# A change to a kernel

A Trainium2 kernel in raw Bass. Each change is traced through the code before it is run; then its result is given, and at the end why.

## The inputs

From the reference program:

~~~python
D_MODEL = 2048
BATCH = 1
SEQ = 256
DEPTH = 1
MEM_LEN = 256
MEM_HEADS = 4
MEM_HEAD_DIM = D_MODEL // MEM_HEADS
SC_W = D_MODEL // 4
SC_K = 3
RW_HEAD_DIM = 64
RW_W = D_MODEL // 4
RW_HEADS = RW_W // RW_HEAD_DIM
RW_LORA_W = 96
RW_LORA_A = 96
RW_LORA_G = 256
RW_DECAY_SCALE = math.exp(-0.5)
RW_LN_EPS = 64e-5
RET_HEADS = 4
RET_DK = 128
RET_DV = 2 * RET_DK
RET_CHUNK = 128
RET_LN_EPS = 1e-5
NSA_HEADS = 8
NSA_KV_HEADS = 2
NSA_DH = 64
NSA_GROUP = NSA_HEADS // NSA_KV_HEADS
CMP_LEN = 32
CMP_STRIDE = 16
CMP_HIDDEN = 256
SEL_BLOCK = 64
SEL_TOP = 16
WINDOW = 512
Q_BLOCK = 128
FFN_DIM = 5632
FFN_K = 3
ROPE_THETA = 10000.0
EPS = 1e-6
N_BRANCH = 4
SC_SIZES = (SC_W, SC_W, SC_W)
RW_SIZES = (RW_W, RW_W, RW_W, RW_LORA_W, RW_LORA_A, RW_LORA_G)
RET_SIZES = (RET_HEADS * RET_DK, RET_HEADS * RET_DK, RET_HEADS * RET_DV, RET_HEADS * RET_DV)
NSA_SIZES = (NSA_HEADS * NSA_DH,) + (NSA_KV_HEADS * NSA_DH,) * 6 + (NSA_HEADS * 3,)
GATE_SIZES = (D_MODEL,) * N_BRANCH
~~~

The reference program's inputs, by name, type and shape:

~~~text
x: float32 [1, 256, 2048]
mem: float32 [1, 256, 2048]
positions: int32 [1, 256]
ln_mix_pre: float32 [1, 2048]
ln_mix_post: float32 [1, 2048]
ln_mem_q: float32 [1, 2048]
ln_mem_kv: float32 [1, 2048]
ln_mem_post: float32 [1, 2048]
ln_ffn_pre: float32 [1, 2048]
ln_ffn_post: float32 [1, 2048]
w_in: float32 [1, 2048, 16088]
sc_conv: float32 [1, 3, 512]
rw_mu: float32 [1, 1984]
rw_w0: float32 [1, 512]
rw_w2: float32 [1, 96, 512]
rw_a0: float32 [1, 512]
rw_a2: float32 [1, 96, 512]
rw_g2: float32 [1, 256, 512]
rw_k_k: float32 [1, 512]
rw_k_a: float32 [1, 512]
rw_r_k: float32 [1, 8, 64]
rw_lnx_g: float32 [1, 512]
rw_lnx_b: float32 [1, 512]
nsa_cmp_pos: float32 [1, 2, 32, 64]
nsa_cmp_w1: float32 [1, 2, 2048, 256]
nsa_cmp_w2: float32 [1, 2, 256, 64]
w_branch: float32 [1, 2560, 2048]
w_out: float32 [1, 2048, 2048]
mem_wq: float32 [1, 2048, 2048]
mem_wkv: float32 [1, 2048, 4096]
mem_wo: float32 [1, 2048, 2048]
ffn_w_up: float32 [1, 2048, 11264]
ffn_conv_w: float32 [1, 3, 11264]
ffn_conv_b: float32 [1, 11264]
ffn_w_down: float32 [1, 5632, 2048]
~~~

## The kernel

This version passes the check below. Parts that the changes do not touch are left out, as marked.

~~~python
import math
from contextlib import ExitStack
import numpy as np
import concourse.bass as bass
from concourse import mybir
D = 2048
T = 256
P = 128
KT = D // P
MEM_HEADS, MEM_DH = 4, 512
RW_TILES, RW_CH = 4, 64
NCH = T // RW_CH
# ... lines 13 to 23 left out
def constant_columns():
# ... lines 25 to 27 left out
    cols["ident"] = np.eye(P)
# ... lines 29 to 95 left out
M_WOUT = M_LOOP + 6 * (KT - G0_TILES)
M_MK = M_WOUT + KT
M_MV = M_MK + KT
M_WQ = M_MV + KT
# ... lines 100 to 103 left out
R_WOUT = 2 + 4 * (KT - G0_TILES)
R_OFF = M_WOUT - R_WOUT
PAIR_STEP = 4
R_DOWN = M_DOWN - R_OFF
def program(nc, A, const_dram, decay_dram, const_at, out):
# ... lines 109 to 112 left out
    with ctx:
        def sb(name, shape, dt=f32):
            return ctx.enter_context(nc.sbuf_tensor(name, shape, dt))
        sems = {}
        def sem(name):
            if name not in sems:
                sems[name] = ctx.enter_context(nc.semaphore(name))
            return sems[name]
# ... lines 121 to 128 left out
        def part(a, *dims, dt=f32):
            placed[0] += 1
            t = nc.alloc_sbuf_tensor_at(f"part{placed[0]}", [P, math.prod(dims)], dt, offset=region_at + 4 * a)
            names = "abcdef"[:len(dims)]
            return t[:, :].rearrange(f"p ({' '.join(names)}) -> p {' '.join(names)}", **dict(zip(names, dims)))
        def partr(a, *dims):
            return part(a, *dims, dt=mybir.dt.float32r)
        raw = part(0, 2, 2, 8, P)
        wsplit = [partr(8192, 2, 8, P), partr(10240, 2, 8, P), partr(4096, 2, 8, P), partr(6144, 2, 8, P)]
        H = partr(12288, KT, 2 * T)
        trig = part(20480, 2, 2, T)
        cross = part(21504, 2, T)
        gsig = part(22016, T)
        arena = part(22272, 27600)
        def cc(name):
            a, n = const_at[name]
            return cst[:, a:a + n]
# ... lines 146 to 151 left out
        bank = ctx.enter_context(nc.psum_tensor("bank", [P, 2, 512], f32))
        big = bank[:, :, 0:T]
        sm = ctx.enter_context(nc.psum_tensor("sm", [P, 6, 512], f32))
# ... lines 155 to 157 left out
        posf, posi = slab(23056, 256), part(A0 + 23312, T, dt=i32)
# ... lines 159 to 210 left out
        oc, osq = slab(8208, 2048, T), slab(10256, 2048, T)
        rstd4 = slab(2048, 1024, T)
        obr_rw, obr_nsa = s4(Yc), slab(4112, 1024, T)
        g0 = slab(23056, 1024 * G0_TILES).rearrange("p (k j t) -> p k j t", k=G0_TILES, t=T)
        memn = part(12288, KT, T)
        memK = memn
        mtmp = part(20480, 4, T)
        gts = part(28416, 2, 4, T)
        res = part(16384, KT, T)
        sq = part(20480, 2, T)
        pmT = part(20480, 2, 2, T)
        ub = part(20480, 2, 2, T)
        acc = part(22016, T)
        bcross = part(48400, 2, 2, T)
        X1 = partr(22272, KT, 2 * T)
        yD = part(22272, KT, T)
        merged = part(30480, KT, T)
# ... lines 228 to 234 stand in the diff
        gA, gB = partr(12288, 8, 2 * T), partr(30464, FT - 8, 2 * T)
        rawu, gtmp = part(48896, 2, T), part(49408, T)
        def bc(ap, n):
            return ap.unsqueeze(1).to_broadcast([ap.shape[0], n, ap.shape[1]])
        def bl(ap, n):
            return ap.unsqueeze(2).to_broadcast([ap.shape[0], ap.shape[1], n])
        for name in ["chunk_out"] + [f"half_loaded{i}" for i in range(4)]:
            sem(name)
        block = ctx.enter_context(nc.Block())
        @block.sync
        def _(sp):
            sp.dma_start(xT, A["xT"]).then_inc(sem("x_loaded"), 16)
            sp.dma_start(posi[:, :], A["positions"].to_broadcast([P, T])).then_inc(sem("pos_loaded"), 16)
            hl, split = [sem(f"half_loaded{i}") for i in range(4)], sem("lo_done")
            def load(m, w, at):
                cols = w.shape[1]
                first = cols // 2 if cols == 8 * P else 8 * P
# ... lines 252 to 281 left out
            for j in range(KT):
                load(M_WOUT + j, A["w_out"][j], one)
                if j == 1:
                    sp.wait_ge(sem("half_used"), 2 * (M_WOUT - 3) + 2)
# ... lines 286 to 289 left out
            for j in range(KT):
                load(M_MK + j, A["w_mk"][j], one)
            for base, name, count in ((M_MV, "w_mv", 4), (M_WQ, "w_q", 4), (M_WO, "w_o", 4), (M_UP, "w_up", 22),
# ... lines 293 to 299 left out
        def _(pe):
            outd, half_used, lo_done = sem("chunk_out"), sem("half_used"), sem("lo_done")
            def tokens(n):
                for s in range(2):
                    b = bank[:, n % 2, s * T:(s + 1) * T]
                    for h in range(2):
                        w = wsplit[(2 * n + h) % 4]
                        if s == 0:
                            pe.wait_ge(lo_done, 2 * n + h + 1)
                        for k in range(8):
                            pe.matmul(b, H[:, 8 * h + k, s * P:(s + 1) * P], w[:, :, k, :],
                                      start=h == 0 and k == 0, stop=False, skip_group_check=True)
                        for k in range(8):
                            mm = pe.matmul(b[:, 0:P], H[:, 8 * h + k, T + s * P:T + (s + 1) * P], w[:, 0, k, :],
                                           start=False, stop=h == 1 and k == 7, skip_group_check=True)
                        if s == 1:
                            mm.then_inc(half_used, 1)
            def mix_half(n, h):
# ... lines 318 to 326 left out
                b = bank[:, n % 2, :]
                w = wsplit[(2 * n + h) % 4]
                pe.wait_ge(sem("hi_done"), 2 * n + h + 1)
                for term in ("high", "low") if h == 0 else ("low", "high"):
                    if term == "low":
                        pe.wait_ge(lo_done, 2 * n + h + 1)
                    for k in range(8):
# ... lines 334 to 336 left out
                        if term == "high":
                            dst, x = (b[:, 0:60], blk2[:, :, c:c + 30]) if what == "cmp" else (b, H[:, 8 * h + k, :])
                            mm = pe.matmul(dst, w[:, 0, k, :], x, start=h == 0 and k == 0, stop=h == 1 and k == 7,
                                           skip_group_check=True)
                        else:
                            dst, x = (b[:, 30:60], blk2[:, 0, c:c + 30]) if what == "cmp" \
                                else (b[:, T:2 * T], H[:, 8 * h + k, 0:T])
                            mm = pe.matmul(dst, w[:, 1, k, :], x, start=False, stop=False, skip_group_check=True)
                mm.then_inc(half_used, 1)
# ... lines 346 to 350 left out
            def sumsq(src, need, first, done, tiles=KT):
                for k in range(tiles):
                    if k % 4 == 0:
                        pe.wait_ge(sem(need), first + k // 4)
                    mm = pe.matmul(sm[:, 5, 0:T], cc("ones128"), src[:, k, :], start=k == 0, stop=k == tiles - 1)
# ... lines 356 to 369 left out
            eye = lambda r: cst[r, const_at["ident"][0] + r.start:const_at["ident"][0] + r.stop]
            lv = sem("rw_level")
            def rw_lora():
                pe.wait_ge(sem("lora_loaded"), 16 * 3)
                pe.wait_ge(sem("rw_lora_in"), 2)
                for s in range(2):
                    mm = pe.matmul(sm[:, 5, 256 + s * 24:256 + s * 24 + 24], gsig[96:120, s * P:(s + 1) * P],
                                   cc("ident")[96:120, 96:120], start=True, stop=True)
# ... lines 378 to 393 left out
            def rw_kk():
                pe.wait_ge(sem("rw_kk_sq"), 1)
                for j in range(2):
                    mm = pe.matmul(sm[:, 2 + j, :], cc("ones64"), tmp[:, j * 512:(j + 1) * 512], start=True, stop=True)
                mm.then_inc(sem("rw_kk_mm"), 1)
            def rw_bonus():
                pe.wait_ge(sem("rw_g_out"), 1)
                pe.wait_ge(sem("rw_rk"), 1)
                for j in range(2):
                    mm = pe.matmul(sm[:, j, :], cc("ones64"), Zr[:, j * 512:(j + 1) * 512], start=True, stop=True)
# ... lines 404 to 468 left out
            def rw_mean():
                pe.wait_ge(sem("rw_y_out"), NCH)
                for j in range(2):
                    mm = pe.matmul(sm[:, j, :], cc("ones64"), Yc[:, j * 512:(j + 1) * 512], start=True, stop=True)
                mm.then_inc(sem("rw_norm_mm"), 1)
            def rw_var():
                pe.wait_ge(sem("rw_ysq"), 1)
                for j in range(2):
                    mm = pe.matmul(sm[:, 2 + j, :], cc("ones64"), Xm[:, j * 512:(j + 1) * 512], start=True, stop=True)
                mm.then_inc(sem("rw_norm_mm"), 1)
            def nsa_dup():
                pe.wait_ge(outd, AT[("kv", 1)] + 1)
                for kv in range(2):
                    for g in range(2):
                        mm = pe.matmul(sm[:, 4 + kv, g * T:(g + 1) * T], cc(f"dup{g}"), kvr[:, kv, :],
                                       start=True, stop=True)
                mm.then_inc(sem("nsa_dup_mm"), 1)
            def nsa_rot_k():
                pe.wait_ge(outd, AT[("kv", 5)] + 1)
                pe.wait_ge(sem("nsa_blk"), 2)
                pe.matmul(sm[:, 4, 0:T], cc("rot64"), kvr[:, 2, :], start=True, stop=True)
                mm = pe.matmul(sm[:, 4, T:2 * T], cc("rot64"), kvr[:, 4, :], start=True, stop=True)
                mm.then_inc(sem("nsa_rope_mm"), 1)
            def nsa_dup_k():
                pe.wait_ge(sem("nsa_k_roped"), 1)
                for b in range(2):
                    for g in range(2):
                        mm = pe.matmul(sm[:, 4 + b, g * T:(g + 1) * T], cc(f"dup{g}"), kvr[:, 2 + 2 * b, :],
                                       start=True, stop=True)
                mm.then_inc(sem("nsa_dupk_mm"), 1)
            def nsa_vtok():
                pe.wait_ge(sem("nsa_kx"), 1)
                for b in range(2):
                    for s in range(2):
                        mm = pe.matmul(sm[:, 4, (2 * b + s) * P:(2 * b + s + 1) * P], kvr[:, 3 + 2 * b, s * P:(s + 1) * P],
                                       cc("ident"), start=True, stop=True)
# ... lines 505 to 518 left out
            def nsa_rot_kc():
                pe.wait_ge(sem("nsa_kc0"), 1)
                pe.matmul(sm[:, 4, 64:94], cc("rot64"), kc0, start=True, stop=True).then_inc(sem("nsa_rope_mm"), 1)
            def nsa_rot_q():
# ... lines 523 to 525 left out
                for j in range(2):
                    mm = pe.matmul(sm[:, 4 + j, :], cc("rot64"), qn[:, 2 * j:2 * j + 2, :], start=True, stop=True)
# ... lines 528 to 535 left out
            def nsa_cmp_T():
                pe.wait_ge(sem("nsa_pcs"), 1)
                for q in range(4):
                    for s in range(2):
                        u = 4 * q + 2 * s
                        mm = pe.matmul(sm[0:64, 4 + q // 2, (q % 2) * T + s * P:(q % 2) * T + s * P + P],
                                       pcs[:, u:u + 2].rearrange("p h c -> p (h c)"), cc("ident"), start=True, stop=True)
# ... lines 543 to 552 left out
            def unit_T(u):
# ... lines 554 to 556 left out
                for h in range(2):
                    pe.matmul(sm[:, 2, h * T:h * T + P], pu[:, h * P:(h + 1) * P], cc("ident"), start=True, stop=True)
                    pe.matmul(sm[:, 2, h * T + P:h * T + T], pu[:, 256 + h * T:256 + h * T + P], cc("ident"),
                              start=True, stop=True)
                    mm = pe.matmul(sm[:, 3, h * P:(h + 1) * P], pu[:, 256 + h * T + P:256 + h * T + T], cc("ident"),
                                   start=True, stop=True)
                mm.then_inc(sem("nsa_T_mm"), 1)
            def unit_pv(u):
# ... lines 565 to 572 left out
                for h in range(2):
                    r = slice(64 * h, 64 * h + 64)
                    pe.matmul(sm[r, 4 + q % 2, 0:T], vtok[:, b, 0, 64 * g:64 * g + 64], pT[:, h * T:(h + 1) * T],
                              start=b == 0, stop=False, skip_group_check=True)
                    mm = pe.matmul(sm[r, 4 + q % 2, P:T], vtok[:, b, 1, 64 * g:64 * g + 64],
                                   pT[:, 512 + h * P:512 + (h + 1) * P], start=False, stop=False,
                                   skip_group_check=True)
                if b == 1:
                    mm = pe.matmul(sm[:, 4 + q % 2, 0:T], vcx[:, g, :], pcT[:, q, :], start=False, stop=True,
                                   skip_group_check=True)
                mm.then_inc(sem("nsa_pv_mm"), 1)
            def ret_rot():
                pe.wait_ge(sem("nsa_o"), 4)
                for j in range(4):
                    mm = pe.matmul(sm[:, j, :], cc("rot128"), rqk[:, 2 * j:2 * j + 2, :], start=True, stop=True)
# ... lines 588 to 603 left out
            def ret_sum(src, need, val, name):
                pe.wait_ge(sem(need), val)
                for h in range(4):
                    for j in range(2):
                        mm = pe.matmul(sm[:, 4 + h // 2, h % 2 * T:h % 2 * T + T], cc("ones128"), src[:, 2 * h + j, :],
# ... lines 609 to 712 left out
            prod_out = sem("prod_out")
            one = lambda k, v: v
            def high_products(m, h, at, x, k0, n, dst, start, stop=False):
                pe.wait_ge(sem("hi_done"), at(2, 2 * m + h + 1))
                w = wsplit[(2 * m + h) % 4]
                for k in range(n):
                    mm = pe.matmul(dst, w[:, 0, k, :], x[:, k0 + k, :], start=start and k == 0,
                                   stop=stop and k == n - 1, skip_group_check=True)
                return mm
            def low_products(m, h, at, x, k0, n, dst, stop):
                pe.wait_ge(lo_done, at(2, 2 * m + h + 1))
                w = wsplit[(2 * m + h) % 4]
                for k in range(n):
                    mm = pe.matmul(dst[:, T:2 * T], w[:, 1, k, :], x[:, k0 + k, 0:T], start=False,
                                   stop=stop and k == n - 1, skip_group_check=True)
                return mm
            def products(m, at, x0, k0, n0, x1, k1, n1, dst, start=True, stop=True, split=None):
# ... lines 730 to 732 left out
                low_products(m, 0, at, x0, k0, n0, dst, False).then_inc(half_used, 1)
# ... lines 734 to 736 left out
                high_products(m, 1, at, x1, k1, n1, dst, False, stop).then_inc(half_used, 1)
            def chunk(m, at, x, split=None):
                pe.wait_ge(prod_out, at(1, m - R_OFF - 1))
                products(m, at, x, 0, 8, x, 8, 8, bank[:, m % 2, :], split=split)
            def branches(m, at, pair, atp):
                for x in range(2):
                    if pair + x >= 2:
                        pe.wait_ge(sem("branch_out"), atp(pair + x - 1))
                    for h in range(2):
                        k0, n = [(8, 4), (12, 4), (0, 8), (16, 4)][2 * x + h]
                        high_products(m + x, h, at, X2, k0, n, sm[:, 2 * x + h, :], True)
                    for h in range(2):
                        k0, n = [(8, 4), (12, 4), (0, 8), (16, 4)][2 * x + h]
                        low_products(m + x, h, at, X2, k0, n, sm[:, 2 * x + h, :], True).then_inc(half_used, 1)
            def loop(base, count, x):
                with pe.Fori(0, count) as i:
                    for j in range(4):
                        chunk(base + j, lambda k, v: i * (4 * k) + v, x)
            def y_norm(step):
                pe.wait_ge(sem("y_acc"), 17 * step + 17)
                pe.matmul(sm[:, 5, 0:T], cc("ones128"), acc, start=True, stop=True).then_inc(sem("norm_mm"), 1)
# ... lines 758 to 761 left out
            def merge(i, tiles):
                at = lambda k, v: i * (12 * k) + v
                for t in range(tiles):
                    for j in range(4):
                        m = M_LOOP + 6 * t + j
                        pe.wait_ge(prod_out, i * 8 + (4 * t + j + 1))
                        products(m, at, H, 0, 8, H, 8, 8, bank[:, j % 2, :])
                    branches(M_LOOP + 6 * t + 4, at, 2 * (G0_TILES + t), lambda v: i * 4 + v)
            with pe.Fori(0, PAIRS) as i:
                merge(i, 2)
            merge(PAIRS, 1)
            for j in range(KT):
                chunk(M_WOUT + j, one, X1, (2, 4) if j == 0 else None)
                if j == 8:
                    sumsq(msq, "quarter_sums", 1, "norm_mm", 4)
            pe.wait_ge(sem("stream_split"), 8)
            for j in range(KT):
                chunk(M_MK + j, one, X2)
                if j == 0:
# ... lines 781 to 802 stand in the diff
                    for k in range(4):
                        mm = pe.matmul(sm[:, h % 2, s * T:(s + 1) * T], qT[:, 4 * h + k, s * P:(s + 1) * P],
                                       memK[:, 4 * h + k, :], start=k == 0, stop=k == 3)
                mm.then_inc(sem("ma_s_mm"), 1)
            def turned(h):
                pe.wait_ge(sem("ma_pn"), h + 1)
                for m in range(2):
                    for s in range(2):
                        mm = pe.matmul(sm[:, 2, m * T + s * P:m * T + (s + 1) * P], pm[:, s, m * P:(m + 1) * P],
                                       cc("ident"), start=True, stop=True)
                mm.then_inc(sem("ma_T_mm"), 1)
            def values(h):
                pe.wait_ge(sem("ma_pT"), h + 1)
                if h:
                    pe.wait_ge(sem("ma_o"), h)
                for k in range(4):
                    for m in range(2):
                        mm = pe.matmul(sm[:, 3 + k // 2, k % 2 * T:k % 2 * T + T],
                                       memV[:, m, (4 * h + k) * P:(4 * h + k + 1) * P], pmT[:, h % 2, m, :],
                                       start=m == 0, stop=m == 1)
# ... lines 823 to 830 stand in the diff
                    scores(j // 4 - 1)
                elif j >= 4 and j % 4 == 3:
                    turned(j // 4 - 1)
            values(2)
            scores(3)
            turned(3)
            values(3)
            pe.wait_ge(sem("ma_o"), 4)
            loop(M_WO, 4, X2)
            y_norm(1)
            chunk(M_UP, one, X1, (14, 16))
            sumsq(msq, "res_sq", 9, "norm_mm")
            for j in range(1, 4):
                chunk(M_UP + j, one, X1)
            loop(M_UP + 4, 21, X1)
            with pe.Fori(0, 8) as i:
                for t in range(2):
                    pe.wait_ge(prod_out, i * 2 + (R_DOWN + t - 1))
                    for j in range(4):
# ... lines 850 to 852 left out
                        products(M_DOWN + 4 * t + j, lambda k, v: i * (8 * k) + v, *first, 8, *second, 3,
                                 bank[:, t, :], j == 0, j == 3)
            y_norm(2)
        @block.scalar
        def _(act):
            outd = sem("chunk_out")
            act.sem_inc(sem("prod_out"), 2)
            act.dma_start(cst[:, :], const_dram).then_inc(sem("consts_loaded"), 16)
            act.dma_start(vec[:, :], A["vec"]).then_inc(sem("consts_loaded"), 16)
            cp, idt = ACT.Copy, ACT.Identity
# ... lines 863 to 869 left out
            half_loaded, half_used = [sem(f"half_loaded{i}") for i in range(4)], sem("half_used")
            one = lambda k, v: v
            def high(m, h, at, n=8):
                act.wait_ge(half_loaded[2 * (m % 2) + h], at(8, 16 * (m // 2 + 1)))
                if m >= 2:
                    act.wait_ge(half_used, at(2, 2 * m + h - 3))
                act.activation(wsplit[(2 * m + h) % 4][:, 0, 0:n, :], raw[:, m % 2, h, 0:n, :], cp)                    .then_inc(sem("hi_done"), 1)
            def width(m, h):
                return (((4, 4), (8, 4))[m % 2])[h] if M_BR <= m < M_LOOP else 8
            high(0, 0, one)
            high(0, 1, one)
            std(1)
            for q in range(4):
                act.wait_ge(sem("h_ready"), q + 1)
                act.activation(H[:, 4 * q:4 * q + 4, 0:T], xT[:, 4 * q:4 * q + 4, :], cp) \
                   .then_inc(sem("hsplit_high"), 1)
            high(1, 0, one)
            def mix_cross(n):
                act.wait_ge(half_used, 2 * n + 2)
                what = MIX[n][0]
                if what == "rv":
                    s = bank[:, n % 2, :].rearrange("p (s l c) -> p s l c", s=2, l=2)[:, :, 1, :]
                    d = cross[:, n % 2, :].rearrange("p (s c) -> p s c", s=2)
                elif what == "cmp":
                    s, d = bank[:, n % 2, 30:60], cross[:, n % 2, 0:30]
                else:
                    s, d = bank[:, n % 2, T:2 * T], cross[:, n % 2, :]
                act.activation(d, s, cp).then_inc(sem("mix_cross"), 1)
            at_half = [0]
            def go(n, h=0):
                while at_half[0] < 2 * n + h:
                    k, z = divmod(at_half[0], 2)
                    at_half[0] += 1
                    if z == 0:
                        high(k + 1, 1, one, width(k + 1, 1))
                    else:
                        high(k + 2, 0, one, width(k + 2, 0))
# ... lines 907 to 910 left out
            def rw_kk():
                act.wait_ge(sem("rw_mixed"), 1)
                for i in range(4):
                    mm = act.activation(s4(kk)[:, i, :], s4(Zk)[:, i, :], cp, scale=vv("rw_k_k", i))
# ... lines 915 to 942 left out
            def rw_gout():
                act.wait_ge(sem("rw_g_mm"), 1)
                act.activation(gl, sm[:, 0:2, :].rearrange("p b t -> p (b t)"), cp).then_inc(sem("rw_g_out"), 1)
            def wide(b, w=64):
                return sm[:, b:b + 2, :].rearrange("p b (g t) -> p (b g) t", t=w)
            def rw_v_out():
                act.wait_ge(sem("rw_s3_mm"), 2)
                act.activation(g16(Vt), wide(2), cp).then_inc(sem("rw_v_out"), 1)
            def rw_c_out():
                act.wait_ge(sem("rw_s4_mm"), 2)
                act.activation(g16(Ct), wide(2), cp).then_inc(sem("rw_s4_out"), 1)
# ... lines 954 to 956 left out
            def rw_rhs_out(c):
                act.wait_ge(sem("rw_rhs_mm"), c + 1)
                act.activation(q2(X0), quad(0, 0), cp).then_inc(sem("rw_rhs_out"), 1)
            def rw_y_out(c):
                act.wait_ge(sem("rw_y_mm"), c + 1)
                for b in range(2):
                    mm = act.activation(g16(Yc).rearrange("p (i c) t -> p i c t", c=4)[:, 2 * b:2 * b + 2, c, :],
                                        sm[:, b, 128:256].rearrange("p (j t) -> p j t", t=64), cp)
# ... lines 965 to 971 left out
            def nsa_kx():
                act.wait_ge(sem("zeroed"), 5)
                act.wait_ge(sem("nsa_dupk_mm"), 1)
                for h in range(2):
                    r = slice(64 * h, 64 * h + 64)
                    for b in range(2):
                        mm = act.activation(kx[r, b, :, h, :], sm[r, 4 + b, :].rearrange("p (g t) -> p g t", g=2), cp)
                mm.then_inc(sem("nsa_kx"), 1)
            def nsa_vt():
                act.wait_ge(sem("nsa_vtok_mm"), 1)
                act.activation(vtok.rearrange("p b s c -> p (b s c)"), sm[:, 4, :], cp).then_inc(sem("nsa_vtok"), 1)
            def nsa_vcx():
                act.wait_ge(sem("zeroed"), 7)
                act.wait_ge(sem("nsa_cmp_mm"), 2)
                for h in range(2):
                    r = slice(32 * h, 32 * h + 32)
                    mm = act.activation(vcx[r, :, 64 * h:64 * h + 64],
                                        sm[r, 5, 0:128].rearrange("p (g t) -> p g t", g=2), cp)
# ... lines 990 to 995 left out
            def blk_high(kv):
                act.wait_ge(sem("nsa_blk"), kv + 1)
                act.activation(blk2[:, 0, 480 * kv:480 * kv + 480], blk[:, kv].rearrange("p i g c -> p (i g c)"), cp) \
# ... lines 999 to 1002 left out
            def nsa_pcT():
                act.wait_ge(sem("nsa_cmpT_mm"), 1)
                act.activation(pcT, sm[0:64, 4:6, :].rearrange("p b (q t) -> p (b q) t", t=T), cp) \
# ... lines 1006 to 1017 left out
            def unit_pT(u):
# ... lines 1019 to 1021 left out
                act.activation(pT[:, 0:512], sm[:, 2, :], cp)
                act.activation(pT[:, 512:768], sm[:, 3, 0:256], cp).then_inc(sem("nsa_pT"), 1)
                if u % 2 == 0 and u:
                    unit_o(u // 2 - 1)
            def unit_o(q):
                act.wait_ge(sem("nsa_pv_mm"), 2 * q + 2)
                act.activation(obr_nsa[:, q, :], sm[:, 4 + q % 2, 0:T], cp).then_inc(sem("nsa_o"), 1)
            def obr_high(src, n, x, name, need):
                act.wait_ge(sem(name), need)
                act.activation(X2[:, x:x + n, 0:T], src, cp).then_inc(sem("obr_high"), 1)
            def ret_o():
                act.wait_ge(sem("ret_mm"), 3)
                act.activation(oc.rearrange("p i t -> p (i t)"), sm[:, 0:4, :].rearrange("p b t -> p (b t)"), cp) \
# ... lines 1035 to 1134 left out
            def cross_out(m, at, b):
                act.wait_ge(half_used, at(2, 2 * m + 2))
                act.activation(cross[:, b, :], bank[:, b, T:2 * T], cp).then_inc(sem("cross_out"), 1)
            def branch_cross(m, at, x):
                act.wait_ge(half_used, at(2, 2 * m + 2))
                act.activation(bcross[:, x], sm[:, 2 * x:2 * x + 2, T:2 * T], cp).then_inc(sem("branch_cross"), 1)
            high(M_BR + 1, 1, one, 4)
            for t in range(G0_TILES):
                for x in range(2):
                    m = M_BR + 2 * t + x
                    high(m + 2, 0, one, width(m + 2, 0))
                    branch_cross(m, one, x)
                    high(m + 2, 1, one, width(m + 2, 1))
                if t == 0:
                    g0_gates(2)
            def merged_high(q):
                act.wait_ge(sem("merged"), 4 * q + 4)
                act.activation(X1[:, 4 * q:4 * q + 4, 0:T], merged[:, 4 * q:4 * q + 4, :], cp) \
                   .then_inc(sem("stream_high"), 1)
            def merge(i, tiles):
                at = lambda k, v: i * (12 * k) + v
                for t in range(tiles):
                    for j in range(6):
                        m = M_LOOP + 6 * t + j
                        high(m + 2, 0, at)
                        if j < 4:
                            cross_out(m, at, j % 2)
                        else:
                            if j == 4:
                                act.wait_ge(sem("prod_out"), i * 8 + (2 + 4 * t + 4))
                                act.activation(gts[:, t], gts[:, t], ACT.Sigmoid).then_inc(sem("gates"), 1)
                            branch_cross(m, at, j - 4)
                        if tiles == 1 and j == 5:
                            merged_high(3)
                        high(m + 2, 1, at)
                        if tiles == 1 and j == 4:
# ... lines 1171 to 1175 left out
            def position(m, at):
                high(m + 2, 0, at)
                cross_out(m, at, m % 2)
                high(m + 2, 1, at)
            for j in range(KT):
                position(M_WOUT + j, one)
# ... lines 1182 to 1190 left out
                elif 10 <= j < 14:
                    q = j - 10
                    act.wait_ge(sem("mem_n"), q + 1)
                    act.activation(X2[:, 4 * q:4 * q + 4, 0:T], memn[:, 4 * q:4 * q + 4, :], cp) \
                       .then_inc(sem("stream_high"), 1)
            for j in range(KT):
                position(M_MK + j, one)
                if j == 1:
                    std(3)
                elif 2 <= j < 6:
                    q = j - 2
                    act.wait_ge(sem("res_ready"), q + 1)
                    act.activation(yT[:, 4 * q:4 * q + 4, :], res[:, 4 * q:4 * q + 4, :], ACT.Square) \
                       .then_inc(sem("res_sq"), 1)
                elif j == 9:
                    std(4)
                elif 11 <= j < 15:
                    q = j - 11
                    act.wait_ge(sem("h_ready"), q + 5)
                    act.activation(X1[:, 4 * q:4 * q + 4, 0:T], yT[:, 4 * q:4 * q + 4, :], cp) \
                       .then_inc(sem("stream_high"), 1)
            def loop(base, count):
# ... lines 1213 to 1222 stand in the diff
                    act.wait_ge(sem("ma_T_mm"), h)
                for s in range(2):
                    mm = act.activation(pm[:, s, :], sm[:, h % 2, s * T:(s + 1) * T], ACT.Exp,
                                        bias=mnb[:, s:s + 1], scale=MEM_DH ** -0.5, accum_out=msum[:, s:s + 1])
                mm.then_inc(sem("ma_p"), 1)
            def turned(h):
                act.wait_ge(sem("ma_T_mm"), h + 1)
                act.activation(pmT[:, h % 2].rearrange("p s t -> p (s t)"), sm[:, 2, :], cp).then_inc(sem("ma_pT"), 1)
            def values_high(h):
# ... lines 1232 to 1245 stand in the diff
                    softmax(j // 4 - 1)
                elif j >= 4 and j % 4 == 3:
                    turned(j // 4 - 1)
            values_high(2)
            softmax(3)
            turned(3)
            values_high(3)
            loop(M_WO, 4)
            std(5)
            for q in range(4):
                act.wait_ge(sem("res_ready"), 4 + q + 1)
                for k in range(4 * q, 4 * q + 4):
                    mm = act.activation(yT[:, k, :], res[:, k, :], cp, scale=vv("ln_ffn_pre", k))
                mm.then_inc(sem("h_ready"), 1)
                act.wait_ge(sem("h_ready"), 9 + q)
                act.activation(X1[:, 4 * q:4 * q + 4, 0:T], yT[:, 4 * q:4 * q + 4, :], cp).then_inc(sem("stream_high"), 1)
                act.activation(msq[:, 4 * q:4 * q + 4, :], res[:, 4 * q:4 * q + 4, :], ACT.Square).then_inc(sem("res_sq"), 1)
            std(6)
            w2, b0 = VEC_AT["ffn_conv_w"][0] + 176, VEC_AT["ffn_conv_b"][0]
            for first, count, g in ((0, 8 // PAIR_STEP, gA), (4, (FT - 8) // PAIR_STEP, gB)):
                with act.Fori(0, count) as i:
                    def inner_high(p):
                        act.wait_ge(sem("ffn_product"), i * PAIR_STEP + (2 * first + p + 1))
                        act.activation(g[:, bass.ds(i * PAIR_STEP + p, 1), 0:T], gtmp.unsqueeze(1), cp) \
                           .then_inc(sem("g_high"), 1)
                    for p in range(PAIR_STEP):
                        for s in range(2):
# ... lines 1273 to 1276 left out
                            high(m + 2, 0, at)
                            if s == 0 and p:
                                inner_high(p - 1)
                            cross_out(m, at, s)
# ... lines 1281 to 1284 left out
                            high(m + 2, 1, at)
# ... lines 1286 to 1289 left out
            def down(i, ahead):
                for t in range(2):
                    for j in range(4):
                        m = M_DOWN + 4 * t + j
                        at = lambda k, v: i * (8 * k) + v
                        if m + 2 < ahead:
                            high(m + 2, 0, at)
                        if j == 3:
                            cross_out(m, at, t)
                        if m + 2 < ahead:
                            high(m + 2, 1, at)
# ... lines 1301 to 1305 left out
        def _(pool):
# ... lines 1307 to 1368 left out
            def y_tile(step, i, n, value, tile):
                pool.wait_ge(sem("prod_out"), value)
# ... lines 1371 to 1376 left out
            for j in range(KT):
                y_tile(0, 0, j, M_WOUT + j - R_OFF + 1, yT[:, j:j + 1, :])
# ... lines 1379 to 1381 left out
            pool.wait_ge(sem("prod_out"), M_WO - R_OFF)
            pool.memset(acc, 0.0).then_inc(sem("y_acc"), 1)
            with pool.Fori(0, 4) as i:
                for j in range(4):
                    y_tile(1, i * 4, j, i * 4 + (M_WO + j - R_OFF + 1), yT[:, bass.ds(i * 4 + j, 1), :])
# ... lines 1387 to 1398 left out
            pool.wait_ge(sem("prod_out"), R_DOWN)
# ... lines 1400 to 1404 left out
        def _(dve):
# ... lines 1406 to 1414 left out
            def inv_std(k):
                dve.wait_ge(sem("norm_mm"), k)
                mark(ts(rstd[:, :], sm[:, 5, 0:T], 1.0 / D, EPS, MUL, ADD), "norm_var", k)
# ... lines 1418 to 1424 left out
            def low(m, h, at, n=8):
                dve.wait_ge(sem("hi_done"), at(2, 2 * m + h + 1))
                w = wsplit[(2 * m + h) % 4]
                tt(w[:, 1, 0:n, :], raw[:, m % 2, h, 0:n, :], w[:, 0, 0:n, :].bitcast(f32), SUB).then_inc(sem("lo_done"), 1)
# ... lines 1429 to 1436 left out
            def evict(n):
                dve.wait_ge(sem("mix_cross"), n + 1)
                what, i = MIX[n]
                rows, s, c = P, bank[:, n % 2, 0:T], cross[:, n % 2, :]
# ... lines 1441 to 1452 left out
                elif what == "cmp":
# ... lines 1454 to 1456 left out
                    s, c = bank[:, n % 2, 0:30], cross[:, n % 2, 0:30]
# ... lines 1458 to 1467 left out
                elif what == "rv":
                    if i == 0:
                        dve.wait_ge(sem("rw_y_mm"), NCH)
                    s = bank[:, n % 2, :].rearrange("p (s l c) -> p s l c", s=2, l=2)[:, :, 0, :]
# ... lines 1472 to 1481 left out
            def go(n, h=0):
                while at_half[0] < 2 * n + h:
                    k, z = divmod(at_half[0], 2)
                    at_half[0] += 1
                    if z == 0:
                        low(k + 1, 1, one, width(k + 1, 1))
                    else:
                        low(k + 2, 0, one, width(k + 2, 0))
# ... lines 1490 to 1496 left out
            low(0, 0, one)
            low(0, 1, one)
# ... lines 1499 to 1507 left out
            low(1, 0, one)
# ... lines 1509 to 1514 left out
            ts(trig[:, 0], bc(posf[:, :], 2), cc("inv_ret"), None, MUL)
            go(2)
            link(ts(trig[:, 1], bc(posf[:, :], 2), cc("inv_nsa"), None, MUL))
# ... lines 1518 to 1586 left out
            def obr_low(src, n, x, need):
                dve.wait_ge(sem("obr_high"), need)
                tt(X2[:, x:x + n, T:2 * T], src, X2[:, x:x + n, 0:T].bitcast(f32), SUB) \
                    .then_inc(sem("obr_split"), 1)
            def masked(dst, src, name):
                return tt(g16(dst), src, bc(cc(name), 16), MUL)
# ... lines 1593 to 1597 left out
            stt(g16(M1), quarter[:, :, 1, :], -1.0, bc(cc("incl"), 16), MUL, MUL)
# ... lines 1599 to 1601 left out
            tt(g16(Xm), bc(cc("eye64"), 16), g16(P1), SUB)
# ... lines 1603 to 1611 left out
            mark(tt(g16(Zm), bc(cc("eye64"), 16), g16(Zm), SUB), "rw_x_ready", 1)
# ... lines 1613 to 1683 left out
            def cmp_arg():
                dve.wait_ge(sem("nsa_cmps_mm"), 1)
                src = sm[:, 4, 0:240].rearrange("p (q s h c) -> p q s h c", q=4, s=2, h=2)
                for s in range(2):
                    for h in range(2):
                        mm = tt(e5[:, :, s, h, :], src[:, :, s, h, :], bc(cc("cmp_neg")[:, 15 * s:15 * s + 15], 4), ADD)
# ... lines 1690 to 1692 left out
            def cmp_p():
                dve.wait_ge(sem("nsa_cmp_e"), 1)
                for s in range(2):
                    for h in range(2):
                        mm = tt(e5[:, :, s, h, :], e5[:, :, s, h, :], bc(cc("cmp_seen")[:, 15 * s:15 * s + 15], 4), MUL)
# ... lines 1698 to 1708 left out
            def unit_max(u):
# ... lines 1710 to 1712 left out
                tt(t0, t0, bc(cc("causal"), 2), ADD)
                link(tt(t1[:, :, P:T], t1[:, :, P:T], bc(cc("causal"), 2), ADD))
# ... lines 1715 to 1854 left out
            def ma_low(h):
                s = slice(4 * h, 4 * h + 4)
                dve.wait_ge(sem("ma_o_high"), h + 1)
                tt(X2[:, s, T:2 * T], sm[:, 3:5, :].rearrange("p b (k t) -> p (b k) t", t=T),
                   X2[:, s, 0:T].bitcast(f32), SUB).then_inc(sem("ma_o"), 1)
            def add_cross(dst, number, b):
                dve.wait_ge(sem("cross_out"), number)
                tt(dst, bank[:, b:b + 1, 0:T], cross[:, b:b + 1, :], ADD).then_inc(sem("prod_out"), 1)
# ... lines 1863 to 1877 left out
            low(M_BR + 1, 1, one, 4)
# ... lines 1879 to 1883 left out
            for t in range(G0_TILES):
                for x in range(2):
                    m = M_BR + 2 * t + x
                    low(m + 2, 0, one, width(m + 2, 0))
                    dve.wait_ge(sem("g0_gates"), t + 1)
                    branch(x, 2 * t + x + 1, g0[:, t], mstep)
                    low(m + 2, 1, one, width(m + 2, 1))
                merge_tile(slice(t, t + 1), t + 1, mstep)
            def merge(i, tiles):
# ... lines 1893 to 1898 left out
                for t in range(tiles):
                    for j in range(6):
                        m = M_LOOP + 6 * t + j
                        low(m + 2, 0, at)
                        if j < 4:
                            add_cross(gts[:, t, j:j + 1, :], i * 8 + (4 * t + j + 1), j % 2)
# ... lines 1905 to 1908 left out
                        if j == 5:
                            tile = G0_TILES + t
                            tile = slice(i * 2 + tile, i * 2 + tile + 1) if tiles == 1 else bass.ds(i * 2 + tile, 1)
                            merge_tile(tile, i * 2 + (G0_TILES + t + 1), lstep)
                            if tiles == 1:
                                low_quarter(X1, merged, 3, "stream_high", 1, "stream_split")
                        low(m + 2, 1, at)
                        if tiles == 1 and j == 4:
                            for q in range(3):
                                low_quarter(X1, merged, q, "stream_high", 1, "stream_split")
                assert merges[0] - before == 3 * tiles
# ... lines 1920 to 1923 left out
            def position(m, at, dst):
                low(m + 2, 0, at)
                add_cross(dst, at(1, m - R_OFF - 1), m % 2)
                low(m + 2, 1, at)
# ... lines 1928 to 1933 left out
            for j in range(KT):
                position(M_WOUT + j, one, yT[:, j:j + 1, :])
                if j == 9:
                    inv_std(2)
                elif 10 <= j < 14:
                    scaled_quarter(memn, memn, j - 10, "ln_mem_kv", "mem_n", j - 9)
                    low_quarter(X2, memn, j - 10, "stream_high", 5, "stream_split")
            for j in range(KT):
                position(M_MK + j, one, memK[:, j:j + 1, :])
                if j == 1:
                    inv_std(3)
                    dve.wait_ge(sem("x_loaded"), 32)
                elif 2 <= j < 6:
                    res_quarter(j - 2, 0, yT, "ln_mix_post")
                elif j == 9:
                    inv_std(4)
                elif 10 <= j < 14:
# ... lines 1951 to 1958 stand in the diff
                        position(base + j, lambda k, v: i * (4 * k) + v, dst[:, bass.ds(i * 4 + j, 1), :])
            def softmax(h):
                dve.wait_ge(sem("ma_s_mm"), h + 1)
                if h:
                    dve.wait_ge(sem("ma_p"), h)
                link(dve.tensor_reduce(mmax, sm[:, h % 2, :].rearrange("p (s t) -> p s t", s=2), AX.X, MAX))
                mark(ts(mnb, mmax, -MEM_DH ** -0.5, None, MUL), "ma_max", h + 1)
                dve.wait_ge(sem("ma_p"), h + 1)
                link(dve.reciprocal(msum, msum))
                mark(tt(pm, pm, bl(msum, T), MUL), "ma_pn", h + 1)
            for j in range(KT):
                position(M_WQ + j, one, qT[:, j:j + 1, :])
                if j >= 8 and j % 4 == 0:
                    ma_low(j // 4 - 2)
                elif j >= 4 and j % 4 == 1:
                    softmax(j // 4 - 1)
            ma_low(2)
# ... lines 1976 to 1986 left out
            for first, rounds, g in ((0, 8 // PAIR_STEP, gA), (4, (FT - 8) // PAIR_STEP, gB)):
                with dve.Fori(0, rounds) as i:
                    for p in range(PAIR_STEP):
                        for s in range(2):
# ... lines 1991 to 1996 left out
                            low(m + 2, 0, at)
                            add_cross(rawu[:, s:s + 1, :], at(1, m - R_OFF - 1), s)
                            dve.wait_ge(sem("prod_out"), at(1, m - R_OFF + 1))
                            tt(r, r, rstd[:, :], MUL).then_inc(sem("ffn_scaled"), 1)
                            low(m + 2, 1, at)
# ... lines 2002 to 2007 left out
            def down(i, ahead):
                for t in range(2):
                    for j in range(4):
                        m = M_DOWN + 4 * t + j
                        at = lambda k, v: i * (8 * k) + v
                        if m + 2 < ahead:
                            low(m + 2, 0, at)
                        if j == 3:
                            tile = slice(2 * i + t, 2 * i + t + 1) if ahead < M_END else bass.ds(i * 2 + t, 1)
                            add_cross(yD[:, tile, :], i * 2 + (R_DOWN + t - 1), t)
                        if m + 2 < ahead:
                            low(m + 2, 1, at)
# ... lines 2020 to 2025 left out
def tiles(w, m=P):
    k = w.shape[0] // P
    return w.reshape(k, P, w.shape[1] // m, m).transpose(2, 1, 0, 3).reshape(w.shape[1] // m, P, k * m)
def columns(v):
    return v.reshape(-1, P).T
def layout(x):
# ... lines 2032 to 2035 left out
    a["xT"] = x["x"][0].T.reshape(KT, P, T).transpose(1, 0, 2)
    a["memT"] = x["mem"][0].T.reshape(KT, P, T).transpose(1, 0, 2)
    a["positions"] = x["positions"]
    a["w_rw"] = np.concatenate([tiles(w_in[:, RW:RW + 1536]), tiles(w_in[:, RW + 1728:RW + 1984])])
    za = np.concatenate([w_in[:, RW + 1632:RW + 1728], w_in[:, NSA + 1280:NSA + 1304], np.zeros((D, 8), np.float32)], 1)
    a["w_zwa"] = np.concatenate([tiles(w_in[:, RW + 1536:RW + 1664]), tiles(za)])
    sc = tiles(w_in[:, :1536])
    a["w_sc"] = sc.reshape(3, 4, P, -1).transpose(1, 0, 2, 3).reshape(12, P, -1)
    a["w_nq"] = tiles(w_in[:, NSA:NSA + 512])
    a["w_kv"] = tiles(w_in[:, NSA + 512:NSA + 1280])
    a["w_rq"] = tiles(w_in[:, RET:RET + 512])
    a["w_rk"] = tiles(w_in[:, RET + 512:RET + 1024])
    a["w_rv"] = tiles(w_in[:, RET + 1024:RET + 2048])
    a["w_rg"] = tiles(w_in[:, RET + 2048:RET + 3072])
    for j in range(4):
        a[f"w_g{j}"] = tiles(w_in[:, GATE + j * D:GATE + (j + 1) * D])
    a["w_brab"] = tiles(x["w_branch"][0][:1024])
    a["w_brcd"] = tiles(x["w_branch"][0][1024:])
    a["w_cmp1"] = np.concatenate([tiles(x["nsa_cmp_w1"][0, k]) for k in range(2)])
    w2 = x["nsa_cmp_w2"][0].reshape(2, 2, P, 64).transpose(2, 0, 1, 3)
    a["w_cmp2"] = np.concatenate([np.concatenate([w2, w2], -1)[:, 0].reshape(P, 2 * P), w2[:, 1].reshape(P, P)], 1)
# ... lines 2057 to 2063 stand in the diff
    mu = x["rw_mu"][0]
    parts = {k: columns(x[k][0]) for k in ("ln_mix_pre", "ln_mix_post", "ln_mem_q", "ln_mem_kv", "ln_mem_post",
                                           "ln_ffn_pre", "ln_ffn_post", "rw_w0", "rw_a0", "rw_k_k", "rw_k_a",
                                           "rw_r_k", "rw_lnx_g", "rw_lnx_b", "sc_conv")}
    parts["rw_mu"] = columns(np.concatenate([mu[:1632], z(32), mu[1632:1728], z(32), mu[1728:]]))
    parts["cmp_pos"] = x["nsa_cmp_pos"][0].reshape(2, 16, P).transpose(2, 0, 1).reshape(P, 32)
    pair = lambda v: v.reshape(-1, 2, FT, P).transpose(3, 0, 2, 1).reshape(P, -1)
    parts["ffn_conv_w"] = pair(x["ffn_conv_w"][0])
    parts["ffn_conv_b"] = pair(x["ffn_conv_b"][0])
    a["vec"] = np.concatenate([parts[n] for n, _ in VEC], 1)
    return {k: np.ascontiguousarray(v) for k, v in a.items()}
def kernel(**inputs):
    import concourse.bacc as bacc
    from concourse.bass_utils import run_bass_kernel_spmd
    arrays = layout({k: np.asarray(v) for k, v in inputs.items()})
    consts, const_at = build_constants()
    arrays["constants"] = consts
# ... lines 2081 to 2088 left out
    return np.ascontiguousarray(y.transpose(2, 1, 0).reshape(1, T, D))
~~~

## The check

Each version is built for the chip and then run in the instruction-level simulator with its race detector on. The run must end, and the outputs must be finite and agree with the reference within bounds. A version can fail by a data race, a semaphore race, a deadlock, NaN or inf, wrong values, a read of memory that it has not written, or a refusal by the build. The simulator fills memory that was never written with NaN and refuses most reads of bytes that still belong to an earlier tile. The race detector takes semaphore waits and drains, with what follows from them, as order. Queue order serves between TensorE's matmuls and transposes, except in the row-tile case below; on another engine it does not order a compute instruction's write after an earlier compute instruction's read, whatever the distance. It also counts as data races, when nothing orders them, two engines on one PSUM bank and 32-partition quadrant, reads included; two matmuls from different row tiles of one tiling mode into one bank and quadrant; and two Pool instructions in which different Q7 cores both read or both write the same 16 partitions, the cores being counted from each operand's start partition. A wait on an engine's compute instruction covers its earlier compute instructions. Most reads of SBUF or PSUM bytes last written under another tensor's name are refused, padding included.

## Change 1, to the kernel above

~~~diff
--- before.py
+++ after.py
@@ -228,7 +228,6 @@
         msq = merged
         memV = part(30480, 2, D)
         pm = part(34576, 2, T)
-        vt = part(34576, 2, T)
         X2 = partr(35088, 20, 2 * T)
         yT = part(45328, KT, T)
         qT = yT
@@ -781,22 +780,28 @@
                     y_norm(0)
                 elif j == 8:
                     sumsq(yT, "quarter_sums", 2, "norm_mm", 4)
-            def v_turned(j):
-                pe.wait_ge(prod_out, M_MV + j - R_OFF + 1)
-                if j >= 2:
-                    pe.wait_ge(sem("v_out"), j - 1)
-                for s in range(2):
-                    mm = pe.matmul(sm[:, j % 2, s * P:(s + 1) * P], vt[:, j % 2, s * P:(s + 1) * P], cc("ident"),
-                                   start=True, stop=True)
-                mm.then_inc(sem("v_T_mm"), 1)
-            for j in range(KT):
-                chunk(M_MV + j, one, X2)
-                if j:
-                    v_turned(j - 1)
+            def memory_values(m, late, s):
+                b = bank[:, s, :]
+                pe.wait_ge(prod_out, m - R_OFF + s)
+                for q in range(2 * late, 2 * late + 2):
+                    w = wsplit[(2 * m + q) % 4].rearrange("p l k c -> p l (k c)").rearrange("p l (k c) -> p l k c", c=2 * P)
+                    pe.wait_ge(lo_done, 2 * m + q + 1)
+                    for k in range(4):
+                        pe.matmul(b, X2[:, 4 * q + k, s * P:(s + 1) * P], w[:, :, k, :], start=q == 0 and k == 0,
+                                  stop=False, skip_group_check=True)
+                    for k in range(4):
+                        mm = pe.matmul(b[:, 0:T], X2[:, 4 * q + k, T + s * P:T + (s + 1) * P], w[:, 0, k, :],
+                                       start=False, stop=q == 3 and k == 3, skip_group_check=True)
+                    if s == 1:
+                        mm.then_inc(half_used, 1)
+                if late and s == 0:
+                    mm.then_inc(sem("v_first"), 1)
+            for j in range(0, KT, 2):
+                for late in range(2):
+                    for s in range(2):
+                        memory_values(M_MV + j, late, s)
             def scores(h):
                 pe.wait_ge(prod_out, M_WQ + 4 * h + 4 - R_OFF)
-                if h == 0:
-                    pe.wait_ge(sem("v_out"), KT)
                 if h >= 2:
                     pe.wait_ge(sem("ma_p"), h - 1)
                 for s in range(2):
@@ -823,8 +828,6 @@
                 mm.then_inc(sem("ma_o_mm"), 1)
             for j in range(KT):
                 chunk(M_WQ + j, one, X1, (10, 12) if j == 0 else None)
-                if j == 0:
-                    v_turned(KT - 1)
                 if j >= 4 and j % 4 == 0:
                     if j >= 8:
                         values(j // 4 - 2)
@@ -1213,10 +1216,6 @@
                 with act.Fori(0, count) as i:
                     for j in range(4):
                         position(base + j, lambda k, v: i * (4 * k) + v)
-            def v_out(j):
-                act.wait_ge(sem("v_T_mm"), j + 1)
-                act.activation(memV[:, :, j * P:(j + 1) * P], sm[:, j % 2, 0:T].rearrange("p (s t) -> p s t", s=2), cp) \
-                   .then_inc(sem("v_out"), 1)
             def softmax(h):
                 act.wait_ge(sem("ma_max"), h + 1)
                 if h:
@@ -1232,14 +1231,17 @@
                 act.wait_ge(sem("ma_o_mm"), h + 1)
                 act.activation(X2[:, 4 * h:4 * h + 4, 0:T], sm[:, 3:5, :].rearrange("p b (k t) -> p (b k) t", t=T), cp) \
                    .then_inc(sem("ma_o_high"), 1)
-            for j in range(KT):
-                position(M_MV + j, one)
-                if j:
-                    v_out(j - 1)
+            for j in range(0, KT, 2):
+                m = M_MV + j
+                high(m + 2, 0, one)
+                high(m + 2, 1, one)
+                act.wait_ge(sem("v_first"), j // 2 + 1)
+                act.activation(cross[:, 0, :], bank[:, 0, T:2 * T], cp).then_inc(sem("cross_out"), 1)
+                high(m + 3, 0, one)
+                cross_out(m + 1, one, 1)
+                high(m + 3, 1, one)
             for j in range(KT):
                 position(M_WQ + j, one)
-                if j == 0:
-                    v_out(KT - 1)
                 if j >= 8 and j % 4 == 0:
                     values_high(j // 4 - 2)
                 elif j >= 4 and j % 4 == 1:
@@ -1951,8 +1953,14 @@
                     scaled_quarter(yT, res, j - 10, "ln_mem_q", "h_ready", j - 5)
                 if 11 <= j < 15:
                     low_quarter(X1, yT, j - 11, "stream_high", 9, "stream_split")
-            for j in range(KT):
-                position(M_MV + j, one, vt[:, j % 2:j % 2 + 1, :])
+            for j in range(0, KT, 2):
+                m = M_MV + j
+                low(m + 2, 0, one)
+                low(m + 2, 1, one)
+                add_cross(memV[:, 0:1, j * P:(j + 2) * P], m - R_OFF - 1, 0)
+                low(m + 3, 0, one)
+                add_cross(memV[:, 1:2, j * P:(j + 2) * P], m - R_OFF, 1)
+                low(m + 3, 1, one)
             def loop(base, dst):
                 with dve.Fori(0, 4) as i:
                     for j in range(4):
@@ -2057,7 +2065,9 @@
     a["lora_wa"] = np.stack([x["rw_w2"][0], x["rw_a2"][0]], 1)
     a["lora_g"] = x["rw_g2"][0].reshape(2, P, 512).transpose(1, 0, 2)
     a["w_out"], a["w_q"], a["w_o"] = [tiles(x[k][0]) for k in ("w_out", "mem_wq", "mem_wo")]
-    a["w_mk"], a["w_mv"] = tiles(x["mem_wkv"][0][:, :D]), tiles(x["mem_wkv"][0][:, D:])
+    a["w_mk"] = tiles(x["mem_wkv"][0][:, :D])
+    mv = tiles(x["mem_wkv"][0][:, D:], 2 * P)
+    a["w_mv"] = mv.reshape(8, P, 2, 8 * T).transpose(0, 2, 1, 3).reshape(KT, P, 8 * T)
     up = tiles(x["ffn_w_up"][0])
     a["w_up"] = up.reshape(2, FT, P, -1).transpose(1, 0, 2, 3).reshape(2 * FT, P, -1)
     a["w_dn"] = tiles(x["ffn_w_down"][0]).reshape(KT, P, 4, 11 * P).transpose(0, 2, 1, 3).reshape(4 * KT, P, 11 * P)
~~~

### Trace

**Step 1. The hunks in order.**
- Buffers: the name `vt` (2×T at 34576) goes. `memV` (2×D at 30480), `pm` and `X2` stay.
- PE: `v_turned` and `chunk(M_MV + j, one, X2)` go. `memory_values(m, late, s)` comes in. It touches `bank[:, s, :]`, all four `wsplit` slots, `prod_out`, `lo_done`, `half_used` and the new semaphore `v_first`. The `v_out` wait in `scores` goes.
- PE, WQ loop: `v_turned(KT - 1)` goes.
- ACT: `v_out(j)` goes, with its reads of `sm` banks 0 and 1 and its writes of `memV`.
- ACT, MV loop: pairs of chunks, with four `high` calls, one wait on `v_first`, and two copies into `cross` with `cross_out` increments.
- DVE, MV loop: pairs, with four `low` calls and two `add_cross` calls straight into `memV`.
- Layout: `w_mv` is tiled 256 columns wide and split in two along k.

**Step 2. Weight layout.** `tiles(w, 2 * P)` gives [8, 128, 16·256]. `reshape(8, P, 2, 2048).transpose(0, 2, 1, 3)` gives 16 chunks of [128, 2048]. The even chunk holds k tiles 0 to 7 and the odd chunk k tiles 8 to 15, each 256 columns wide. A half is 1024 elements, which is four k tiles of 256 columns. The view of `w` has l=2, k=4, c=256, and the activation index is `X2[:, 4 * q + k, ...]`, so q = 0..3 covers 0..15. Slot `(2 * m + q) % 4` equals the slot `high` fills for (m, 0), (m, 1), (m+1, 0), (m+1, 1). The layout matches.

**Step 3. Shapes and arithmetic.** For token tile s, the high X2 against both l parts gives [128 tokens, 2·256], which is one full 512-column bank. The low X2 against l = 0 goes to `b[:, 0:T]`. The ACT copy of columns T..2T gives [128, 256], and `add_cross` writes `memV[:, s:s+1, j*128:(j+2)*128]`, shape [128, 1, 256]. The last pair, j = 14, ends at column 2048. The bank is opened once, by q == 0 and k == 0. The values would be right.

**Step 4. What does `prod_out` hold before product m?** ACT starts it with `act.sem_inc(sem("prod_out"), 2)`. Each `add_cross` adds 1. The merge loops make 4·(KT − G0_TILES) of these, so at M_WOUT the count is `R_WOUT = 2 + 4 * (KT - G0_TILES)`, and `R_OFF = M_WOUT - R_WOUT`. Just before product m completes, the count is therefore m − R_OFF; after it, m − R_OFF + 1. The removed line `pe.wait_ge(prod_out, M_MV + j - R_OFF + 1)`, which waited for product j itself, agrees. So do Pool's `M_WOUT + j - R_OFF + 1` and the wait in `scores` for M_WQ + 4h + 4 − R_OFF. `chunk` waits for m − R_OFF − 1, that is, for product m − 2, the last user of its bank.

**Step 5. The first pair, m = M_MV.** Write C = M_MV − R_OFF. Once all MK products are out, `prod_out` is C. The PE order is (late 0, s 0), (late 0, s 1), (late 1, s 0), (late 1, s 1).
- (0, 0): `pe.wait_ge(prod_out, m - R_OFF + s)` asks for C. It is met once the last MK product is out.
- (0, 1): the same line asks for C + 1. Does anything reach C + 1 while the PE stands here?

**Step 6. The increment that would give C + 1.** It is DVE's `add_cross(memV[:, 0:1, ...], m - R_OFF - 1, 0)`, which waits for `cross_out` >= C − 1. Before this pair, `cross_out` trails `prod_out` by the initial 2 and holds C − 2. The missing increment is ACT's first copy in the new loop, which stands behind `act.wait_ge(sem("v_first"), j // 2 + 1)`, that is 1. `v_first` is raised only under `if late and s == 0`, in call (1, 0), which the PE issues after (0, 1). The PE runs its queue in order, so it cannot reach (1, 0) while (0, 1) waits. The cycle is PE (0, 1) → `prod_out` C + 1 → DVE `add_cross` → `cross_out` C − 1 → ACT copy → `v_first` 1 → PE (1, 0), behind PE (0, 1).

**Step 7. Is there an earlier closure of the same kind?** ACT's `high(m + 2, 0, one)` waits for `half_used` >= 2(m+2) − 3 = 2m + 1. Before the pair, the count is 2m, two halves for each earlier chunk. The next increment is under `if s == 1`, in call (0, 1) after q = 0. ACT therefore stops even before its `v_first` wait, on the same blocked PE call. DVE's `low(m + 2, 0)` waits for `hi_done` 2(m+2) + 1, which comes from that ACT call. All three engines stand.

**Step 8. Could another engine raise `prod_out`?** The totals of step 4 account for every count through `R_WOUT`, `M_WO - R_OFF` and `R_DOWN`, so an unprinted extra increment would break those waits. Pool waits only on later values. The printed Pool line at `M_WO - R_OFF` is farther still. Could the DVE have run ahead? Its program is ordered, and its `add_cross` for bank 0 needs the count of step 6.

**Step 9. Bank parity.** The old code used `m % 2` and the new one uses s. The FFN code calls `add_cross(..., s)` and `cross_out(m, at, s)` against `chunk(M_UP + j)`, whose bank is `m % 2`. M_UP is therefore even, and M_MV, which is 48 less, is even as well. The raw slots also match.

**Step 10. The remaining places.** `memV` is written by DVE under its own name, and `scores` for head 0 waits on `prod_out` past all MV products. `values` reads `memV` after that, so the removed `v_out` wait would be covered. The PE's first call needs `lo_done` 2m + 1 and 2m + 2, and those halves were split during the MK loop. In that call, bank 0 was freed by the read of product m − 2, which the wait for C covers. No access before the stop lacks an order.

**Step 11. Weighing.** Layout, shapes and increment totals hold. The wait in `memory_values` for s = 1 is one too high: it asks for the result of bank 0 of the same pair before the PE has issued the second half that completes it. The stop is met in the first MV pair and does not depend on timing. The forecast is a deadlock, with PE at `prod_out`, ACT at `half_used` and DVE at `hi_done`.

Verdict before the run: it deadlocks (chance of passing: 3 in 100).

### Result

The version deadlocked.

~~~text
DeadlockException: Deadlock detected!
simulate(): machine quiescent with 19 timeline(s) still parked — deadlock:
  core 0 I-11020: parked on SemWait { wait: SyncWait { sync_type: semaphore, id: 111, ant_name: Some("half_used"), wait_mode: sem_ge_imm, wait_value: Some(389), wait_reg: None }, receive_overhead_ns: 8 }
  core 0 I-12357: parked on SemWait { wait: SyncWait { sync_type: semaphore, id: 190, ant_name: Some("prod_out"), wait_mode: sem_ge_imm, wait_value: Some(118), wait_reg: None }, receive_overhead_ns: 35 }
  core 0 I-14331: parked on SemWait { wait: SyncWait { sync_type: semaphore, id: 120, ant_name: Some("hi_done"), wait_mode: sem_ge_imm, wait_value: Some(393), wait_reg: None }, receive_overhead_ns: 7 }
[cut]
~~~

## Trying a fix

Step 6 found this fault. `half_used` 389 and `hi_done` 393 give m = 194, the first MV pair. `prod_out` 118 is likely Pool's `M_WO - R_OFF`, so C is 86 and the PE's cut wait asks 87. Bank s needs only product m + s - 2 out, hence m - R_OFF - 1 + s.

~~~diff
--- before.py
+++ after.py
@@ -783,5 +783,5 @@
             def memory_values(m, late, s):
                 b = bank[:, s, :]
-                pe.wait_ge(prod_out, m - R_OFF + s)
+                pe.wait_ge(prod_out, m - R_OFF - 1 + s)
                 for q in range(2 * late, 2 * late + 2):
                     w = wsplit[(2 * m + q) % 4].rearrange("p l k c -> p l (k c)").rearrange("p l (k c) -> p l k c", c=2 * P)
~~~

Call (0, 1) then needs only C, which the last MK product supplies, so the PE can raise `half_used` and later `v_first`. Each pair's waits still free its bank and its `cross` slot, and the next pair waits for products m and m + 1. The counts of `half_used`, `cross_out` and `prod_out` balance. The remaining risk is a hidden fault after the stop, such as an ordering gap at `memV` or in the removed `v_out` path; it looks small. Chance of passing: 90 in 100.

The patched version passed the check.

The pass confirms that the pair now runs to its end and that no hidden race or wrong value shows in the simulator; the patched version was not run on a chip. The patch cures the fault and keeps the whole change. In the two late calls the wait is already met, so it adds no order. No other printed wait has the slip. C as 86 rests on the try's likely reading of 118 as Pool's wait.

## Why change 1 failed

The code decides the case: a wait that frees a bank must cover the eviction of that bank's previous user, and may not ask for an eviction that needs a call later in the same queue, because the PE queue is in order and later calls cannot supply the count. Before the change, `chunk` asked for product m − 2, and `v_turned(j - 1)` stood behind all products that it waited for. A chip would hang too (not run): the wait has no other source.

The trace in hindsight. The cause is the one forecast. Steps 5 and 6 decided it, and step 7 is borne out by the two waits of ACT and DVE at m = 194. Step 8's remark that Pool's wait at `M_WO - R_OFF` is farther fits the parked 118. Step 9's parity holds: M_MV is 194, which is even. Steps 2, 3 and 10 found layout, arithmetic and ordering sound, and the patched version passes. Of the lines that they rest on, the patch alters only the wait of step 10: for s = 0 it falls from C to C − 1 in the first pair, which is still the count after product m − 2.

To carry over. When one accumulation group is split into calls interleaved over two banks, make each bank-free wait at least the count after that bank's previous user, and check that no wait asks for an eviction whose producer comes later in the same queue.
